# A change to a kernel

A Trainium2 kernel in Tile. Each change is traced through the code before it is run; then its result is given, and at the end why.

## The inputs

From the reference program:

~~~python
D_MODEL = 1024
BATCH = 1
SEQ = 1024
DEPTH = 1
DSA_PATTERNS = ((128, 1), (512, 4), (2048, 16))
DSA_GROUPS = 3
DSA_HEADS = 8
DSA_HEAD_DIM = 64
DSA_WIDTH = DSA_HEADS * DSA_HEAD_DIM
DSA_BLOCK = 128
ROPE_THETA = 10000.0
GDN_HEADS = 8
GDN_KEY_DIM = 64
GDN_VAL_DIM = 64
GDN_K_WIDTH = GDN_HEADS * GDN_KEY_DIM
GDN_V_WIDTH = GDN_HEADS * GDN_VAL_DIM
GDN_CONV = 4
GDN_CHUNK = 64
NORM_EPS = 1e-6
IN_SIZES = (
    DSA_GROUPS * 3 * DSA_WIDTH,
    DSA_WIDTH,
    2 * GDN_K_WIDTH + GDN_V_WIDTH,
    GDN_V_WIDTH,
    GDN_HEADS,
    GDN_HEADS,
    D_MODEL,
    D_MODEL,
)
IN_WIDTH = sum(IN_SIZES)
kernel_name = 'hybrid_dilated_attn_gated_deltanet_block'
_drawn_inputs = setup_inputs
def setup_inputs(seed: int = 0) -> dict:
    key = jax.random.key(seed)
    ks = jax.random.split(key, 12)
    f32 = jnp.float32
    x = jax.random.normal(ks[0], (BATCH, SEQ, D_MODEL), f32)
    norm_w = 1.0 + 0.05 * jax.random.normal(ks[1], (DEPTH, D_MODEL), f32)
    w_in = jax.random.normal(ks[2], (DEPTH, D_MODEL, IN_WIDTH), f32) * D_MODEL ** -0.5
    conv_w = jax.random.normal(ks[3], (DEPTH, GDN_CONV, 2 * GDN_K_WIDTH + GDN_V_WIDTH), f32) * GDN_CONV ** -0.5
    a_log = jnp.log(jax.random.uniform(ks[4], (DEPTH, GDN_HEADS), f32, 1.0, 16.0))
    dt_bias = 0.5 * jax.random.normal(ks[5], (DEPTH, GDN_HEADS), f32)
    gdn_norm_w = 1.0 + 0.05 * jax.random.normal(ks[6], (DEPTH, GDN_VAL_DIM), f32)
    w_up_a = jax.random.normal(ks[7], (DEPTH, DSA_WIDTH, D_MODEL), f32) * DSA_WIDTH ** -0.5
    w_up_b = jax.random.normal(ks[8], (DEPTH, GDN_V_WIDTH, D_MODEL), f32) * GDN_V_WIDTH ** -0.5
    w_out = jax.random.normal(ks[9], (DEPTH, D_MODEL, D_MODEL), f32) * D_MODEL ** -0.5
    final_norm_w = 1.0 + 0.05 * jax.random.normal(ks[10], (D_MODEL,), f32)
    return {'x': x, 'norm_w': norm_w, 'w_in': w_in, 'conv_w': conv_w, 'a_log': a_log,
            'dt_bias': dt_bias, 'gdn_norm_w': gdn_norm_w, 'w_up_a': w_up_a, 'w_up_b': w_up_b,
            'w_out': w_out, 'final_norm_w': final_norm_w}
def setup_inputs(seed=0):
    import zlib
    import numpy as np
    out = dict(_drawn_inputs(seed))
    spreads = {}
    factors = {'gdn_norm_w': 3.654}
    for name, (base, spread) in spreads.items():
        noise = np.random.default_rng([zlib.crc32(name.encode()), seed]).standard_normal(out[name].shape)
        drawn = base * np.exp(spread * noise) if base else spread * noise
        out[name] = jnp.asarray(drawn.astype(out[name].dtype))
    for name, factor in factors.items():
        out[name] = (out[name] * factor).astype(out[name].dtype)
    return out
~~~

## The kernel

This version passes the check below. Parts that the changes do not touch are left out, as marked.

~~~python
from contextlib import ExitStack
import numpy as np
import concourse.bass as bass
import concourse.tile as tile
from concourse import mybir
from concourse._compat import with_exitstack
F32 = mybir.dt.float32
F16 = mybir.dt.float16
BF16 = mybir.dt.bfloat16
AF = mybir.ActivationFunctionType
ALU = mybir.AluOpType
AX = mybir.AxisListType
PSUM = bass.MemoryType.PSUM
S = 1024
D = 1024
KT = 8
EPS = 1e-6
H_SCALE = 16.0
W_SCALE = 256.0
P_SCALE = 1.0 / (H_SCALE * W_SCALE)
NEG = -1.0e30
U_ATT = 0
U_GDN = 18
U_Z = 24
U_GATE = 28
N_UNITS = 36
RUNS = 32
SOLVE_LATER = 1500
ATT_LEAD = 6
ATT_PACE = (2, 2, 1)
ATT_PACE_LAST = (2, 1, 1)
V_LAG = 14
K_LAG = 4
PACE = (3, 2, 3)
def att_unit(g, hs, what):
    return U_ATT + (g * 2 + hs) * 3 + what
def gdn_unit(hb, what):
    return U_GDN + hb * 3 + what
@with_exitstack
def hybrid_block(ctx: ExitStack, tc: tile.TileContext, A, dbg=None):
    nc = tc.nc
    V, SC, PE, GP = nc.vector, nc.scalar, nc.tensor, nc.gpsimd
    def dump(name, ap):
        if dbg and name in dbg:
            nc.sync.dma_start(out=dbg[name], in_=ap)
    def STT(out, in0, scalar, in1, op0, op1, eng=None):
        (eng or V).scalar_tensor_tensor(out, in0, scalar, in1, op0=op0, op1=op1)
    def TT(out, in0, in1, op, eng=None):
        (eng or V).tensor_tensor(out, in0, in1, op)
    ctx.enter_context(tc.manual_schedule(engines={nc.tensor.engine}))
    base = ctx.enter_context(tc.tile_pool(name="base", bufs=1))
    ps = ctx.enter_context(tc.tile_pool(name="ps", bufs=1, space=PSUM))
    def bank(tag, bufs):
        return ps.tile([128, 512], F32, name=f"ps_{tag}", tag=tag, bufs=bufs)
    start = [ctx.enter_context(ExitStack()) for _ in range(2)]
    wst = ctx.enter_context(tc.tile_pool(name="wst", bufs=1))
    sp = start[0].enter_context(tc.tile_pool(name="start", bufs=1))
    spr = start[1].enter_context(tc.tile_pool(name="startr", bufs=1, side="right"))
    xs = [(sp if i < 2 else spr).tile([128, KT, 256], F32, name=f"xs{i}") for i in range(4)]
    def load_x(i):
        for c in range(2):
            nc.sync.dma_start(out=xs[i][:, 4 * c:4 * c + 4], in_=A["xT"][i, :, 4 * c:4 * c + 4])
    load_x(0)
    cons = base.tile([128, A["cons"].shape[1]], F32, name="cons")
    nc.sync.dma_start(out=cons, in_=A["cons"])
    off = [0]
    def part(n):
        off[0] += n
        return cons[:, off[0] - n:off[0]]
    ident = part(128)
    later = part(128)
    upto = part(128)
    ones = part(128)
    half_ind = part(2)
# ... lines 75 to 81 left out
    hide_b = base.tile([128, 64], BF16, name="hide_b")
    ident_b = base.tile([128, 128], BF16, name="ident_b")
    cw = base.tile([128, 12, 4], F32, name="cw")
# ... lines 85 to 87 left out
    epsc = base.tile([128, 1], F32, name="epsc")
    V.memset(epsc, EPS)
    onec = base.tile([128, 1], F32, name="onec")
    V.memset(onec, 1.0)
    h_hi = base.tile([128, KT, S], F16, name="h_hi", tag="h_hi")
    h_lo = base.tile([128, KT, S], F16, name="h_lo", tag="h_lo")
    nw16 = base.tile([128, KT], F32, name="nw16")
    V.tensor_scalar(nw16, normw, H_SCALE, None, op0=ALU.mult)
    first = base.tile([128, 1], F32, name="first")
    SC.activation(first, epsc, AF.Sqrt)
    def load_w(src, c, n=256, eng=None):
        st = wst.tile([128, 4, n], F32, name="wstage", tag="wstage", bufs=2)
        (eng or nc.gpsimd).dma_start(out=st, in_=src[:, 4 * c:4 * c + 4])
        return st
    def w_hi(st, hi, c):
        SC.activation(hi[:, 4 * c:4 * c + 4], st, AF.Copy, scale=W_SCALE)
    def w_lo(st, hi, lo, c):
        STT(lo[:, 4 * c:4 * c + 4], st, W_SCALE, hi[:, 4 * c:4 * c + 4], ALU.mult, ALU.subtract)
    def split_w(src, hi, lo):
        for c in range(2):
            with tc.high_priority():
                st = load_w(src, c, hi.shape[2])
                w_hi(st, hi, c)
                w_lo(st, hi, lo, c)
    def unit_tiles():
        return [wst.tile([128, KT, 256], F16, name=n, tag=n, bufs=2) for n in ("whi", "wlo")]
    def load_unit(src):
        with tc.high_priority():
            hi, lo = unit_tiles()
        split_w(src, hi, lo)
        return hi, lo
    def mm3_steps(out, w, mov, ks=range(KT), first=True, last=True):
        wh, wl = w
        mh, ml = mov
        ks = list(ks)
        for i, k in enumerate(ks):
            PE.matmul(out, lhsT=wh(k), rhs=mh(k), start=first and i == 0, stop=False, skip_group_check=True)
            PE.matmul(out, lhsT=wh(k), rhs=ml(k), start=False, stop=False, skip_group_check=True)
            PE.matmul(out, lhsT=wl(k), rhs=mh(k), start=False, stop=last and i == len(ks) - 1,
                      skip_group_check=True)
            yield
    def mm3(*a, **kw):
        for _ in mm3_steps(*a, **kw):
            pass
    def proj(w, ct, hf, out):
        hi, lo = w
        p = bank("mm", 3)
        cs, ts = slice(ct * 128, ct * 128 + 128), slice(hf * 512, hf * 512 + 512)
        n = 0
        for _ in mm3_steps(p, (lambda k: hi[:, k, cs], lambda k: lo[:, k, cs]),
                           (lambda k: h_hi[:, k, ts], lambda k: h_lo[:, k, ts])):
            n += 1
            if n == KT:
                out(p)
            yield
    class Feed:
        def __init__(self):
            self.units, self.done, self.cur, self.late, self.now = [], set(), None, [], 0
        def add(self, name, src, gen):
            self.units.append((name, src, gen))
        def later(self, n, fn):
            self.late.append((self.now + n, fn))
        def step(self):
            if self.cur is None:
                if len(self.done) == len(self.units):
                    return False
                _, src, gen = self.units[len(self.done)]
                self.cur, self.left = gen(load_unit(src)), RUNS
            next(self.cur)
            self.left -= 1
            if self.left == 0:
                assert next(self.cur, "end") == "end"
                self.done.add(self.units[len(self.done)][0])
                self.cur = None
            self.now += 1
            due = [fn for n, fn in self.late if n <= self.now]
            self.late = [x for x in self.late if x[0] > self.now]
            for fn in due:
                fn()
            return True
        def tick(self, n, limit=None):
            for _ in range(n):
                if limit in self.done or not self.step():
                    break
        def until(self, name):
            while name not in self.done:
                assert self.step()
        def run(self, main, limit=None):
            for n in main:
                self.tick(n, limit)
    feed = Feed()
    rr = base.tile([128, 8], F32, name="rr")
    diag = base.tile([128, 2, 128], F32, name="diag", tag="diag", bufs=1)
    def add_squares(i, acc, c):
        eng = V if i == 0 else GP
        for k in (4 * c, 4 * c + 2):
            dst = acc if k == 0 else sp.tile([128, 2, 256], F32, name="sq", tag="sq", bufs=2)
            SC.activation(dst, xs[i][:, k:k + 2], AF.Square)
            if k:
                TT(acc, acc, dst, ALU.add, eng)
        if c:
            TT(acc[:, 0], acc[:, 0], acc[:, 1], ALU.add, eng)
    def new_acc():
        return sp.tile([128, 2, 256], F32, name="acc", tag="acc", bufs=1)
    def rstd(i, acc):
        pr = bank("G", 2)
        for tt in range(2):
            PE.matmul(pr[:, tt:tt + 1], lhsT=acc[:, 0, tt * 128:tt * 128 + 128], rhs=ones[:, 0:1],
                      start=(tt == 0), stop=True, skip_group_check=True)
        r = rr[:, 2 * i:2 * i + 2]
        SC.activation(r, pr[:, 0:2], AF.Sqrt, bias=epsc, scale=1.0 / D)
        V.reciprocal(r, r)
        TT(diag, ident[:, None, :].to_broadcast([128, 2, 128]), r[:, :, None].to_broadcast([128, 2, 128]), ALU.mult)
    def spread(i):
        pb = bank("G", 2)
        PE.matmul(pb[:, :256], lhsT=ones, rhs=diag.rearrange("p a b -> p (a b)"), start=True, stop=True)
        return pb
    def scale_x(i, pb, c, eng=None):
        for k in range(4 * c, 4 * c + 4):
            x = xs[i][:, k]
            STT(x, x, nw16[:, k:k + 1], pb[:, :256], ALU.mult, ALU.mult, eng)
    def split_h(i, c, n=4):
        for k in range(4 * c, 4 * c + 4, n):
            x, hl = xs[i][:, k:k + n], [h[:, k:k + n, i * 256:i * 256 + 256] for h in (h_hi, h_lo)]
            SC.copy(hl[0], x)
            TT(hl[1], x, hl[0], ALU.subtract)
    def quarter(p, w, ct, i):
        cs, ts = slice(ct * 128, ct * 128 + 128), slice(i * 256, i * 256 + 256)
        mm3(p[:, i % 2 * 256:i % 2 * 256 + 256], (lambda k: w[0][:, k, cs], lambda k: w[1][:, k, cs]),
            (lambda k: h_hi[:, k, ts], lambda k: h_lo[:, k, ts]), first=(i % 2 == 0))
    src = [A["w"][att_unit(2, 0, i)] for i in range(2)]
# ... lines 219 to 251 left out
        for ct in range(2):
# ... lines 253 to 274 left out
    o4 = ctx.enter_context(tc.tile_pool(name="o4", bufs=1))
    oT = {}
    def new_oT(br, ct, pool):
        oT[br, ct] = pool.tile([128, S], F32, name=f"oT{br}{ct}", tag=f"oT{br}", bufs=5)
    dram = {}
# ... lines 280 to 282 left out
    kp_ = ctx.enter_context(ExitStack())
    kp = kp_.enter_context(tc.tile_pool(name="keys", bufs=1, side="right"))
    kT = [kp.tile([128, 16, 64], F32, name=f"kT{c}") for c in range(4)]
    att = ctx.enter_context(ExitStack())
    ap = att.enter_context(tc.tile_pool(name="att", bufs=1, side="right"))
    ropex = ctx.enter_context(ExitStack())
    ropex.enter_context(tc.tile_pool(name="gap", bufs=1)).tile([128, 512], F32, name="gap")
    rp = ropex.enter_context(tc.tile_pool(name="rope", bufs=1))
    tabs = rp.tile([128, 2, S], F32, name="tabs")
    nc.sync.dma_start(out=tabs, in_=A["tabs"])
    amask = ap.tile([128, 384], F32, name="amask")
    nc.sync.dma_start(out=amask, in_=A["amask"])
    DIL = (1, 4, 8)
    def rope_evict(p, ct, offset=None):
        with tc.high_priority(offset=offset):
            x = rp.tile([128, 512], F32, name="rx", tag=f"rx{ct}", bufs=2)
            SC.copy(x, p)
        return x
    def rope_half(g, pt, hf, ab, offset=0):
        d = DIL[g]
        ts = slice(hf * 512, hf * 512 + 512)
        with tc.high_priority(offset=offset):
            cos, sin = tabs[:, 0, ts], tabs[:, 1, ts]
            for n, (u, v, op) in (("A", (0, 1, ALU.subtract)), ("B", (1, 0, ALU.add))):
                t1 = rp.tile([128, 512], F32, name="rt1", tag="rt1", bufs=1)
                t2 = rp.tile([128, 512], F32, name="rt2", tag="rt2", bufs=1)
                TT(t1, ab[u], cos, ALU.mult)
                TT(t2, ab[v], sin, ALU.mult)
                o = rp.tile([128, 512], F32, name="ro", tag="ro", bufs=2)
# ... lines 312 to 318 left out
    def rope_out(pt, pieces):
        with tc.high_priority():
            for name, dst in pieces:
                for hd in range(4):
                    for o in dst(hd):
                        nc.sync.dma_start(out=o, in_=pt[name][32 * hd:32 * hd + 32])
    def rope_tiles():
        return {n: rp.tile([128, S], F16, name=f"pc{n}", tag=f"pc{n}", bufs=1) for n in ("Ah", "Al", "Bh", "Bl")}
    def rope_unit(g, tiles, what):
        def gen(w):
            pt = rope_tiles()
            pieces = pieces_of(tiles(), what)
            for hf in range(2):
                ab = []
                def out(p):
                    ab.append(rope_evict(p, len(ab)))
                    if len(ab) == 2:
                        rope_half(g, pt, hf, ab)
                        if hf == 1:
                            rope_out(pt, pieces)
                for ct in range(2):
                    yield from proj(w, ct, hf, out)
        return gen
    def rope_first(g, ws, pieces):
        pts = [rope_tiles(), {}]
        for n in "AB":
            both = ap.tile([128, 2, S], F16, name=f"pk{n}", tag="Vh" if n == "A" else "Vl", bufs=2)
# ... lines 346 to 348 left out
        ab = [q, [bank("S", 2), bank("S", 2)]]
# ... lines 350 to 356 left out
    def qk_tiles():
        return (ap.tile([128, 4, S], F16, name="Qs", tag="Qs", bufs=2),
                ap.tile([128, 4, S], F16, name="Ks", tag="Ks", bufs=2),
                ap.tile([128, 2, S], F16, name="Kl", tag="Kl", bufs=2))
    def pieces_of(tiles, what):
        Q, K, Kl = tiles[:3]
        def qrow(base_even, base_odd):
            return lambda hd: [Q[b:b + 32, hd] for b in [base_even if hd % 2 == 0 else base_odd]]
        if what == 0:
            return [("Ah", qrow(0, 64)), ("Bh", qrow(32, 96)), ("Al", qrow(64, 0)), ("Bl", qrow(96, 32))]
        return [
            ("Ah", lambda hd: [K[0:32, hd], K[64:96, hd]]),
            ("Bh", lambda hd: [K[32:64, hd], K[96:128, hd]]),
            ("Al", lambda hd: [Kl[64 * (hd % 2):64 * (hd % 2) + 32, hd // 2]]),
            ("Bl", lambda hd: [Kl[64 * (hd % 2) + 32:64 * (hd % 2) + 64, hd // 2]]),
        ]
    def tok(g, h, k, j):
        if g == 0:
            return h[:, k, j * 128:j * 128 + 128]
        if g == 1:
            return h[:, k].rearrange("p (n r) -> p r n", r=4)[:, j // 2, 128 * (j % 2):128 * (j % 2) + 128]
        return h[:, k].rearrange("p (n r) -> p r n", r=8)[:, j]
    def v_unit(g, tiles):
        def gen(w):
            wh, wl = w
            Vh = ap.tile([128, 8, 256], F16, name="Vh", tag="Vh", bufs=2)
            Vl = ap.tile([128, 8, 256], F16, name="Vl", tag="Vl", bufs=2)
            tiles().extend([Vh, Vl])
            for jj in range(4):
                p = bank("mm", 3)
                for u in range(2):
                    j = 2 * jj + u
                    for i, _ in enumerate(mm3_steps(
                            p[:, u * 256:u * 256 + 256], (lambda k: tok(g, h_hi, k, j), lambda k: tok(g, h_lo, k, j)),
                            (lambda k: wh[:, k], lambda k: wl[:, k]), first=(u == 0))):
                        if u == 1 and i == KT - 1:
                            with tc.high_priority():
                                vh = Vh[:, 2 * jj:2 * jj + 2].rearrange("p a b -> p (a b)")
                                vl = Vl[:, 2 * jj:2 * jj + 2].rearrange("p a b -> p (a b)")
                                SC.activation(vh, p, AF.Copy, scale=H_SCALE * P_SCALE)
                                STT(vl, p, H_SCALE * P_SCALE, vh, ALU.mult, ALU.subtract)
                        if i % 2:
                            yield
        return gen
    cexp = 0.125 / (H_SCALE * H_SCALE)
    def att_run(g, hs, ts, pace):
# ... lines 403 to 405 left out
        def blocks(j):
            if g == 2:
                return [j]
            first = j == 0 if g == 0 else j % 2 == 0
            return [j] if first else [j - 1, j]
        def scores(s):
# ... lines 412 to 415 left out
            if par == 0:
                osbs[j] = ap.tile([128, 264], F32, name="osb", tag="osb", bufs=3)
# ... lines 418 to 429 left out
            P = ap.tile([128, 2, 256], F32, name="sm", tag="sm", bufs=2)
# ... lines 431 to 439 left out
        def turn(s):
            nk = len(blocks(steps[s][0]))
            P = Ps.pop(s)
# ... lines 443 to 448 left out
            th = ap.tile([128, 512], F16, name="th", tag="th", bufs=2)
            tl = ap.tile([128, 512], F16, name="tl", tag="tl", bufs=2)
# ... lines 451 to 497 left out
    def combine(hs, j, osb):
        rows = slice(j * 128, j * 128 + 128)
        og = ap.tile([128, 2, 264], F32, name="og", tag="og", bufs=2)
        for i, g in enumerate((1, 2)):
            nc.sync.dma_start(out=og[:, i], in_=dram[g, hs][rows])
        md = ap.tile([128, 3, 8], F32, name="md", tag="md", bufs=2)
        V.tensor_copy(md[:, 0], osb[:, 256:264])
        V.tensor_copy(md[:, 1:3], og[:, :, 256:264])
        sml = ap.tile([128, 3, 4], F32, name="sml", tag="sml", bufs=2)
        f = ap.tile([128, 3, 4], F32, name="f", tag="f", bufs=2)
        mx = ap.tile([128, 3, 4], F32, name="mx", tag="mx", bufs=2)
# ... lines 509 to 511 left out
        SC.activation(f, sml, AF.Exp, scale=-1.0)
# ... lines 513 to 517 left out
        def hv(x):
            return x.rearrange("p (h v) -> p h v", v=64)
        for i, src in ((1, og[:, 0, :256]), (2, og[:, 1, :256]), (0, osb[:, :256])):
            TT(hv(src), hv(src), f[:, i, :, None].to_broadcast([128, 4, 64]), ALU.mult)
        acc = ap.tile([128, 256], F32, name="acc", tag="acc", bufs=2)
        TT(acc, og[:, 0, :256], og[:, 1, :256], ALU.add)
        TT(acc, acc, osb[:, :256], ALU.add)
        def turn_out():
            pt = bank("G", 2)
            for c in range(2):
                PE.transpose(pt[:, c * 128:c * 128 + 128], acc[:, c * 128:c * 128 + 128], ident)
            for c in range(2):
                SC.copy(oT["a", 2 * hs + c][:, rows], pt[:, c * 128:c * 128 + 128])
        return turn_out
    wba = wst.tile([128, 4, 256], F32, name="wba", tag="wstage", bufs=2)[:, 0, :128].rearrange("p (k c) -> p k c", c=16)
    nc.gpsimd.dma_start(out=wba, in_=A["w_ba"])
    wbas = base.tile([128, KT, 32], F16, name="wbas", tag="diag", bufs=1)
    SC.activation(wbas[:, :, 0:16], wba, AF.Copy, scale=W_SCALE)
    STT(wbas[:, :, 16:32], wba, W_SCALE, wbas[:, :, 0:16], ALU.mult, ALU.subtract)
    sig = {}
    gsp = {}
    gpool = [rp, "ro"]
    def gate_unit(i, out):
        br, u = ("a", i) if i < 4 else ("b", i - 4)
        def gen(w):
            for c in range(2):
                for hf in range(2):
                    def take(p):
                        with tc.high_priority():
                            out(br, 2 * u + c, hf, p)
                    yield from proj(w, c, hf, take)
        feed.add(("gate", i), A["w"][U_GATE + i], gen)
    def gate_spill(br, dt, hf, p):
        if hf == 0:
            gsp[br, dt] = tc.dram_tile([128, S], F32, name=f"gsp{br}{dt}")
        t = gpool[0].tile([128, 512], F32, name="gst", tag=gpool[1], bufs=2)
        SC.activation(t, p, AF.Tanh, scale=0.5 * P_SCALE)
        nc.sync.dma_start(out=gsp[br, dt][:, hf * 512:hf * 512 + 512], in_=t)
    def gate_keep(pool, tag, bufs):
        def f(br, dt, hf, p):
            if hf == 0:
                sig[br, dt] = pool().tile([128, S], F32, name=f"sg{br}{dt}", tag=tag, bufs=bufs)
            SC.activation(sig[br, dt][:, hf * 512:hf * 512 + 512], p, AF.Tanh, scale=0.5 * P_SCALE)
        return f
    sets = [(g, hs) for g in (2, 1, 0) for hs in range(2)]
    tiles = {}
    def tiles_of(s):
        def get():
            if s not in tiles:
                tiles[s] = list(qk_tiles())
            return tiles[s]
        return get
    for s in sets:
        src = [A["w"][att_unit(*s, i)] for i in range(3)]
# ... lines 572 to 591 left out
    pp_ = pctx.enter_context(tc.tile_pool(name="gpre", bufs=1))
    gpool[:] = pp_, "gst"
    def conv_unit(hb, what, dst_of, then=None):
        def gen(w):
            for c in range(2):
                cidx = 4 * what + 2 * hb + c
                dst = dst_of(c)
                last = []
                for hf in range(2):
                    def take(p):
                        with tc.high_priority():
                            xc = pp_.tile([128, 515], F32, name="xc", tag="xc", bufs=2)
                            if hf == 0:
                                V.memset(xc[:, 0:3], 0.0)
                            else:
                                V.tensor_copy(xc[:, 0:3], last[0][:, 512:515])
                            SC.copy(xc[:, 3:515], p)
                            a = pp_.tile([128, 512], F32, name="ca", tag="ca", bufs=2)
                            SC.activation(a, p, AF.Copy, scale=cw[:, cidx, 3:4])
                            for j in (2, 1, 0):
                                STT(a, xc[:, j:j + 512], cw[:, cidx, j:j + 1], a, ALU.mult, ALU.add)
                            th = pp_.tile([128, 512], F32, name="cth", tag="cth", bufs=1)
                            SC.activation(th, a, AF.Tanh)
                            STT(dst[:, 8 * hf:8 * hf + 8].rearrange("p c i -> p (c i)"), th, 1.0, a,
                                ALU.add, ALU.mult)
                        last.append(xc)
                        if hf == 1 and then:
                            then(c, dst)
                    yield from proj(w, c, hf, take)
# ... lines 621 to 623 left out
    for hb in range(2):
        conv_unit(hb, 1, lambda c, hb=hb: kT[2 * hb + c])
    ba = pp_.tile([128, 8, 16], F32, name="ba")
# ... lines 627 to 638 left out
    beta = kp.tile([128, 8, 8], F32, name="beta")
    gg = kp.tile([128, 8, 8], F32, name="gg")
    tmpa = pp_.tile([128, 8, 8], F32, name="tmpa")
    SC.activation(beta, ba[:, :, 0:8], AF.Exp, scale=-1.0)
    V.tensor_scalar(beta, beta, 1.0, None, op0=ALU.add)
# ... lines 644 to 646 left out
    SC.activation(tmpa, tmpa, AF.Exp, scale=-1.0)
    SC.activation(tmpa, tmpa, AF.Ln, bias=onec)
    STT(gg, gg, 0.0, tmpa, ALU.max, ALU.add)
    ea = pp_.tile([128, 8], F32, name="ea")
    SC.activation(ea, alog, AF.Exp)
    STT(gg, gg, -1.0, ea[:, None, :].to_broadcast([128, 8, 8]), ALU.mult, ALU.mult)
    eG = kp.tile([128, 8, 8], F32, name="eG")
    eGl = kp.tile([128, 8, 8], F32, name="eGl")
    dec = kp.tile([128, 8, 2, 4], F32, name="dec")
# ... lines 656 to 660 left out
    gx = pp_.tile([128, 8, 2, 8], F32, name="gx")
    for c2 in range(2):
        V.tensor_scalar(gx[:, :, c2], gg, half_ind[:, c2:c2 + 1], None, op0=ALU.mult)
    ones64 = pp_.tile([128, 64], F32, name="ones64")
# ... lines 665 to 676 left out
    for ct in range(4):
        dump(f"oTa{ct}", oT["a", ct])
    att.close()
    gctx = ctx.enter_context(ExitStack())
    gp = gctx.enter_context(tc.tile_pool(name="gdn", bufs=1, side="right"))
    p2_ = pctx.enter_context(tc.tile_pool(name="gpre2", bufs=1))
    def bc(x, n):
        return x[..., None].to_broadcast(list(x.shape) + [n])
    qT = [gp.tile([128, 16, 64], F32, name=f"qT{c}") for c in range(4)]
    E = [gp.tile([128, 8, 2, 2, 64], F32, name=f"E{hb}") for hb in range(2)]
    MT = [gp.tile([128, 8, 2, 2, 64], F32, name=f"MT{hb}") for hb in range(2)]
    Rv = gp.tile([128, 8, 8, 64], F32, name="Rv")
    kss = gp.tile([128, 8, 8], F32, name="kss")
    qss = gp.tile([128, 8, 8], F32, name="qss")
    rk = gp.tile([128, 8, 8], F32, name="rk")
    rq = gp.tile([128, 8, 8], F32, name="rq")
    brk = gp.tile([128, 8, 8], F32, name="brk")
    bgk = gp.tile([128, 8, 8], F32, name="bgk")
    def rnorm(dst, ssum, post):
        tt = p2_.tile([128, 8, 4], F32, name="rn", tag="rn", bufs=2)
        SC.activation(tt, ssum, AF.Sqrt, bias=epsc)
        V.reciprocal(dst, tt)
        if post != 1.0:
            V.tensor_scalar(dst, dst, post, None, op0=ALU.mult)
    def heads_h2(x):
        return x.rearrange("p t (q e) -> p t e q", e=2)
    def decay(hb):
        gh = heads_h2(gg[:, :, 4 * hb:4 * hb + 4])
        for t in range(8):
            gm = p2_.tile([128, 2, 2, 64], F32, name="gm", tag="gm", bufs=2)
            TT(gm, bc(gh[:, t], 64), upto64[:, None, None, :].to_broadcast([128, 2, 2, 64]), ALU.mult)
            p = bank("G", 2)
            PE.matmul(p[:, :256], lhsT=later, rhs=gm.rearrange("p a b c -> p (a b c)"), start=True, stop=False)
            PE.matmul(p[:, :256], lhsT=ident_b, rhs=hide_b[:, None, :].to_broadcast([128, 4, 64]),
                      start=False, stop=True)
            SC.activation(E[hb][:, t].rearrange("p a b c -> p (a b c)"), p[:, :256], AF.Exp)
            feed.tick(2)
    def sumsq(hb, src, dst):
        for t in range(8):
            p = bank("G", 2)
            for c in range(2):
                PE.transpose(p[:, c * 128:c * 128 + 128],
                             src[2 * hb + c][:, 2 * t:2 * t + 2].rearrange("p c i -> p (c i)"), ident)
            sq = p[:, :256].rearrange("p (h c) -> p h c", c=64)
            SC.activation(sq, sq, AF.Square)
            V.tensor_reduce(dst[:, t, 4 * hb:4 * hb + 4], sq, AX.X, ALU.add)
            feed.tick(1)
    def pairs(hb, src, dst):
        for t0 in (0, 4):
            for h2 in range(2):
                p = bank("G", 2)
                rows = slice(64 * h2, 64 * h2 + 64)
                for tt in range(4):
                    for c in range(2):
                        for c2 in range(2):
                            ch = 2 * (t0 + tt) + c2
                            o = (tt * 2 + c) * 64
                            PE.matmul(p[64 * c2:64 * c2 + 64, o:o + 64], lhsT=kT[2 * hb + c][rows, ch],
                                      rhs=src[2 * hb + c][rows, ch], start=(tt == 0 and c == 0), stop=True,
                                      skip_group_check=True)
                fl = lambda x: x[:, t0:t0 + 4, h2].rearrange("p t q i -> p t (q i)")
                TT(fl(dst), p.rearrange("p (t m) -> p t m", t=4), fl(E[hb]), ALU.mult)
                feed.tick(2)
    def keys_side(hb):
        hsl = slice(4 * hb, 4 * hb + 4)
        sumsq(hb, kT, kss)
        rnorm(rk[:, :, hsl], kss[:, :, hsl], 1.0)
        TT(brk[:, :, hsl], rk[:, :, hsl], beta[:, :, hsl], ALU.mult)
        TT(bgk[:, :, hsl], brk[:, :, hsl], eG[:, :, hsl], ALU.mult)
        pack = p2_.tile([128, 2, 8, 4], F32, name="pack", tag="pack", bufs=1)
        for i, x in enumerate((brk, rk)):
            V.tensor_copy(pack[:, i].rearrange("p t (e q) -> p t e q", e=2), heads_h2(x[:, :, hsl]))
        pairs(hb, kT, MT[hb])
        m_d = tc.dram_tile([4, 32, 32, 32], F32, name=f"m_d{hb}")
        for kb in range(4):
            b = kb % 2
            nc.sync.dma_start(out=m_d[kb].rearrange("n j i -> j n i"),
                              in_=MT[hb][32 * kb:32 * kb + 32].rearrange("p t e q i -> p (t e q) i")[:, :, 32 * b:32 * b + 32])
        feed.tick(4)
        pp = bank("G", 2)
        PE.transpose(pp[0:64, 0:128], pack.rearrange("p a t h -> p (a t h)"), ident)
        packT = p2_.tile([64, 128], F32, name="packT", tag="packT", bufs=1)
        SC.copy(packT, pp[0:64, 0:128])
        sc_d = tc.dram_tile([2, 4, 32, 32], F32, name=f"sc_d{hb}")
        for i in range(2):
            nc.sync.dma_start(out=sc_d[i].rearrange("k n i -> n k i"),
                              in_=packT[32 * i:32 * i + 32].rearrange("p (k i) -> p k i", i=32))
        bsc = p2_.tile([128, 2, 32], F32, name="bsc", tag="bsc", bufs=2)
        nc.sync.dma_start(out=bsc, in_=sc_d.rearrange("a k n i -> (k n) a i"))
        return m_d, bsc
    def solve(hb, m_d, bsc):
        As = p2_.tile([128, 32, 32], F32, name="As", tag="As", bufs=1)
# ... lines 769 to 771 left out
        X = p2_.tile([128, 32, 32], F32, name="X", tag="X", bufs=1)
        GP.memset(X, 0.0)
        GP.memset(X.rearrange("p a b -> p (a b)")[:, ::33], 1.0)
        for k in range(31):
            n = 31 - k
            tmp = p2_.tile([128, 256], F32, name="stmp", tag="stmp", bufs=1)
# ... lines 778 to 781 left out
        T1 = p2_.tile([128, 32, 32], F32, name="T1", tag="As", bufs=1)
# ... lines 783 to 789 left out
    def merge(hb, u_d, t_d):
        U = MT[hb]
        T1p = p2_.tile([128, 8, 4, 32], F32, name="T1p", tag="T1p", bufs=1)
# ... lines 793 to 799 left out
        def left(t):
# ... lines 801 to 807 left out
            Y = p2_.tile([128, 4, 32], F32, name="Y", tag="Y", bufs=2)
# ... lines 809 to 814 left out
        def right(t, Y):
            pu = bank("O", 1)
            for h in range(4):
                for c2 in range(2):
                    r = 64 * c2
                    PE.matmul(pu[r:r + 32, h * 32:h * 32 + 32], lhsT=Y[r + 32:r + 64, h],
                              rhs=U[r + 32:r + 64, t, h // 2, h % 2, 32:64],
                              start=(h == 0), stop=True, skip_group_check=True)
            for c2 in range(2):
                r = slice(64 * c2, 64 * c2 + 32)
                SC.copy(U[r, t, :, :, 32:64], pu[r, :128].rearrange("p (e q i) -> p e q i", e=2, q=2))
        Y = None
        for t in range(9):
# ... lines 828 to 832 left out
            Y = nY
    def values(hb):
        def then(c, vT):
            h0 = 4 * hb + 2 * c
            def turn(t0):
                p = bank("O", 1)
                for tt in range(4):
                    PE.transpose(p[:, tt * 128:tt * 128 + 128],
                                 vT[:, 2 * (t0 + tt):2 * (t0 + tt) + 2].rearrange("p c i -> p (c i)"), ident)
                TT(Rv[:, t0:t0 + 4, h0:h0 + 2], p.rearrange("p (t h v) -> p t h v", t=4, v=64),
                   bc(beta[:, t0:t0 + 4, h0:h0 + 2], 64), ALU.mult)
            feed.later(V_LAG, lambda: turn(0))
            feed.later(V_LAG + 3, lambda: turn(4))
        conv_unit(hb, 2, lambda c: p2_.tile([128, 16, 64], F32, name="vT", tag="vT", bufs=2), then)
    for hb in range(2):
        values(hb)
        gate_unit(3 + hb, gate_spill)
    for hb in range(2):
        conv_unit(hb, 0, lambda c, hb=hb: qT[2 * hb + c])
    gate_unit(5, gate_spill)
    side, solved = [], []
    for hb in range(2):
        decay(hb)
    for hb in range(2):
# ... lines 857 to 859 left out
        with tc.high_priority(offset=-SOLVE_LATER):
# ... lines 861 to 863 left out
    for hb in range(2):
        feed.until(("gdn", hb, 0))
        if hb:
            merge(1, *solved[1])
        else:
            feed.tick(K_LAG)
        pairs(hb, qT, E[hb])
        sumsq(hb, qT, qss)
        rnorm(rq[:, :, 4 * hb:4 * hb + 4], qss[:, :, 4 * hb:4 * hb + 4], 0.125)
    feed.until(("gate", 5))
    assert not feed.late
    at, U = E, MT
    pctx.close()
    cctx = ctx.enter_context(ExitStack())
    cp = cctx.enter_context(tc.tile_pool(name="chain", bufs=1, side="right"))
    fp = ctx.enter_context(tc.tile_pool(name="fin", bufs=1))
    fpb = ctx.enter_context(tc.tile_pool(name="finb", bufs=1))
    osp = {}
    zs = {}
    def z_unit(br, u, take):
        def gen(w):
            for c in range(2):
                for hf in range(2):
                    def out(p):
                        take(br, 2 * u + c, hf, p)
                    yield from proj(w, c, hf, out)
        feed.add(("z", br, u), A["w"][U_Z + 2 * (br == "b") + u], gen)
    def z_silu(out, p):
        with tc.high_priority():
            th = fp.tile([128, 512], F32, name="zt", tag="zt", bufs=1)
            SC.activation(th, p, AF.Tanh, scale=0.5 * P_SCALE)
            STT(out, th, 1.0, p, ALU.add, ALU.mult)
    def z_now(br, ct, hf, p):
        ts = slice(hf * 512, hf * 512 + 512)
        gate = fp.tile([128, 512], F32, name="zs", tag="zs", bufs=2)
        z_silu(gate, p)
        STT(gate, gate, 0.5 * P_SCALE * H_SCALE, oT[br, ct][:, ts], ALU.mult, ALU.mult)
        if hf == 0:
            osp[br, ct] = o4.tile([128, 2, S], F16, name=f"os{br}{ct}", tag=f"oT{br}", bufs=5)
        n = osp[br, ct]
        SC.copy(n[:, 0, ts], gate)
        TT(n[:, 1, ts], gate, n[:, 0, ts], ALU.subtract)
    def z_keep(br, ct, hf, p):
        if hf == 0:
            zs[ct] = fpb.tile([128, S], F32, name=f"zb{ct}", tag="oTb", bufs=5)
        z_silu(zs[ct][:, hf * 512:hf * 512 + 512], p)
# ... lines 910 to 913 left out
    Sb = cp.tile([128, 4, 128], F32, name="Sb")
    V.memset(Sb, 0.0)
    oss = gp.tile([128, 8, 8], F32, name="oss")
    ob = Rv
    def pv(x):
        return x.rearrange("p (h v) -> p h v", v=64)
    for t in range(8):
# ... lines 921 to 924 left out
        kdec = cp.tile([128, 8, 64], F32, name="kdec", tag="kdec", bufs=1)
        TT(kdec, pv(pkt), bc(eGl[:, t], 64), ALU.mult)
        oq = cp.tile([128, 8, 64], F32, name="oq", tag="oq", bufs=1)
        vn = cp.tile([128, 8, 64], F32, name="vn", tag="vn", bufs=2)
        for c2 in range(2):
# ... lines 930 to 939 left out
            z = cp.tile([128, 8, 64], F32, name="z", tag="z", bufs=1)
# ... lines 941 to 969 left out
        sq = cp.tile([128, 8, 64], F32, name="gsq2", tag="gsq2", bufs=1)
        SC.activation(sq, ob[:, t], AF.Square)
        V.tensor_reduce(oss[:, t], sq, AX.X, ALU.add)
    fac = gp.tile([128, 8, 8], F32, name="fac")
    TT(fac, rq, rq, ALU.mult)
    STT(fac, fac, 1.0 / 64.0, oss, ALU.mult, ALU.mult)
    SC.activation(fac, fac, AF.Sqrt, bias=epsc)
    V.reciprocal(fac, fac)
    TT(fac, fac, rq, ALU.mult)
    dram["ob"] = tc.dram_tile([S, 512], F32, name="ob_d")
    for t in range(8):
        TT(ob[:, t], ob[:, t], bc(fac[:, t], 64), ALU.mult)
        nc.sync.dma_start(out=dram["ob"][t * 128:t * 128 + 128], in_=ob[:, t].rearrange("p h v -> p (h v)"))
    feed.until(("z", "b", 1))
    cctx.close()
    gctx.close()
    kp_.close()
    fp2 = ctx.enter_context(tc.tile_pool(name="fin2", bufs=1))
    NR = 9
    for i in (6, 7):
        gate_unit(i, gate_keep(lambda: fp2, "sgk", 4))
    ots = []
    def load_ob(hf):
        for t in range(4 * hf, 4 * hf + 4):
            ot = fp2.tile([128, 512], F32, name="ot", tag="ot", bufs=4)
            nc.sync.dma_start(out=ot, in_=dram["ob"][t * 128:t * 128 + 128])
            ots.append(ot)
    load_ob(0)
    feed.until(("gate", 6))
    for hf in range(2):
        if hf:
            load_ob(1)
            for br, dt in sorted(gsp, key=lambda x: x[::-1]):
                sig[br, dt] = fp2.tile([128, S], F32, name=f"sg{br}{dt}", tag="sg2", bufs=NR)
                nc.sync.dma_start(out=sig[br, dt], in_=gsp[br, dt])
        for ct in range(4):
            ts = slice(hf * 512, hf * 512 + 512)
            p = bank("G", 2)
            for t in range(4):
                PE.transpose(p[:, t * 128:t * 128 + 128], ots[4 * hf + t][:, ct * 128:ct * 128 + 128], ident)
            STT(zs[ct][:, ts], p, gnw, zs[ct][:, ts], ALU.mult, ALU.mult)
            n = osp["b", ct] if ("b", ct) in osp else fpb.tile([128, 2, S], F16, name=f"osb{ct}", tag="oTb", bufs=5)
            osp["b", ct] = n
            sc = 0.5 * P_SCALE * H_SCALE
            SC.activation(n[:, 0, ts], zs[ct][:, ts], AF.Copy, scale=sc)
            STT(n[:, 1, ts], zs[ct][:, ts], sc, n[:, 0, ts], ALU.mult, ALU.subtract)
            feed.tick(3)
    feed.until(("gate", 7))
    m_hi = base.tile([128, KT, S], F16, name="m_hi", tag="h_hi")
    m_lo = base.tile([128, KT, S], F16, name="m_lo", tag="h_lo")
    wo_hi = fp2.tile([128, KT, D], F16, name="wo_hi")
    wo_lo = fp2.tile([128, KT, D], F16, name="wo_lo")
    for u in range(4):
        wh, wl = load_unit(A["w_up"][u])
        if u == 2:
            for uu in range(4):
                cs = slice(uu * 256, uu * 256 + 256)
                split_w(A["w_out"][uu], wo_hi[:, :, cs], wo_lo[:, :, cs])
        for c in range(2):
            dt = 2 * u + c
            cs = slice(c * 128, c * 128 + 128)
            for hf in range(2):
                ts = slice(hf * 512, hf * 512 + 512)
                for bi, br in enumerate("ab"):
                    p = bank("S", 2) if bi == 0 else bank("mm", 3)
                    mm3(p, (lambda k: wh[:, k, cs], lambda k: wl[:, k, cs]),
                        (lambda k: osp[br, k - 4 * bi][:, 0, ts], lambda k: osp[br, k - 4 * bi][:, 1, ts]),
                        ks=range(4 * bi, 4 * bi + 4))
                    with tc.high_priority():
                        STT(sig[br, dt][:, ts], sig[br, dt][:, ts], 1.0, p, ALU.add, ALU.mult)
                with tc.high_priority():
                    m = sig["a", dt][:, ts]
                    TT(m, m, sig["b", dt][:, ts], ALU.add)
                    sc = 0.5 * P_SCALE * H_SCALE
                    SC.activation(m_hi[:, dt, ts], m, AF.Copy, scale=sc)
                    STT(m_lo[:, dt, ts], m, sc, m_hi[:, dt, ts], ALU.mult, ALU.subtract)
    fw = fp2.tile([128, D], F32, name="fw")
    nc.sync.dma_start(out=fw, in_=A["fnw"])
    for t in range(8):
        tk = slice(t * 128, t * 128 + 128)
        xr = fp2.tile([128, D], F32, name="xr", tag="sg2", bufs=NR)
        nc.sync.dma_start(out=xr, in_=A["x"][tk])
        ss = fp2.tile([128, 4], F32, name="ss", tag="ss", bufs=2)
        junk = fp2.tile([128, 512], F32, name="junk", tag="sg2", bufs=NR)
# ... lines 1054 to 1065 left out
def _constants():
# ... lines 1067 to 1082 left out
    sc = H_SCALE * P_SCALE
    tabs = np.stack([np.tile(np.cos(ang).T, (4, 1)), np.tile(np.sin(ang).T, (4, 1))], axis=1) * sc
# ... lines 1085 to 1092 left out
    units = []
# ... lines 1094 to 1102 left out
    for hb in range(2):
# ... lines 1104 to 1109 left out
def _layout(x, norm_w, w_in, conv_w, a_log, dt_bias, gdn_norm_w, w_up_a, w_up_b, w_out, final_norm_w):
# ... lines 1111 to 1114 left out
    cons = np.concatenate([
# ... lines 1116 to 1120 left out
        np.tile(np.asarray(gdn_norm_w)[0], 2).reshape(128, 1),
# ... lines 1122 to 1124 left out
    up = np.concatenate([np.asarray(w_up_a)[0], np.asarray(w_up_b)[0]], axis=0)
# ... lines 1126 to 1138 left out
def kernel(**inputs):
    import concourse.bacc as _bacc
    from concourse.bass_utils import run_bass_kernel_spmd as _run
    arrays = _layout(**inputs)
    nc = _bacc.Bacc("TRN2", target_bir_lowering=False, num_devices=1)
    aps = {n: nc.dram_tensor(f"in_{n}", a.shape, mybir.dt.from_np(a.dtype), kind="ExternalInput").ap()
           for n, a in arrays.items()}
    aps["out"] = nc.dram_tensor("out_0", (S, D), F32, kind="ExternalOutput").ap()
    with tile.TileContext(nc) as tc:
        hybrid_block(tc, aps)
    r = _run(nc, [{f"in_{n}": a for n, a in arrays.items()}], core_ids=[0])
    return r.results[0]["out_0"].reshape(1, S, D)
~~~

## The check

Each version is built for the chip and then run in the instruction-level simulator with its race detector on. The run must end, and the outputs must be finite and agree with the reference within bounds. A version can fail by a data race, a semaphore race, a deadlock, NaN or inf, wrong values, a read of memory that it has not written, or a refusal by the build. The simulator fills memory that was never written with NaN and refuses most reads of bytes that still belong to an earlier tile. Tile gives a tile its slot at its first write; tiles of one tag take their slots in the order in which the code first writes them, while other ready work may be reordered; a deadlock over slots is found when the kernel is built.

## Change 1, to the kernel above

~~~diff
--- before.py
+++ after.py
@@ -26,12 +26,14 @@
 N_UNITS = 36
 RUNS = 32
 SOLVE_LATER = 1500
+FETCH = (8, 14)
 ATT_LEAD = 6
 ATT_PACE = (2, 2, 1)
 ATT_PACE_LAST = (2, 1, 1)
 V_LAG = 14
 K_LAG = 4
 PACE = (3, 2, 3)
+OB_LAG = 12
 def att_unit(g, hs, what):
     return U_ATT + (g * 2 + hs) * 3 + what
 def gdn_unit(hb, what):
@@ -103,19 +105,8 @@
         SC.activation(hi[:, 4 * c:4 * c + 4], st, AF.Copy, scale=W_SCALE)
     def w_lo(st, hi, lo, c):
         STT(lo[:, 4 * c:4 * c + 4], st, W_SCALE, hi[:, 4 * c:4 * c + 4], ALU.mult, ALU.subtract)
-    def split_w(src, hi, lo):
-        for c in range(2):
-            with tc.high_priority():
-                st = load_w(src, c, hi.shape[2])
-                w_hi(st, hi, c)
-                w_lo(st, hi, lo, c)
     def unit_tiles():
         return [wst.tile([128, KT, 256], F16, name=n, tag=n, bufs=2) for n in ("whi", "wlo")]
-    def load_unit(src):
-        with tc.high_priority():
-            hi, lo = unit_tiles()
-        split_w(src, hi, lo)
-        return hi, lo
     def mm3_steps(out, w, mov, ks=range(KT), first=True, last=True):
         wh, wl = w
         mh, ml = mov
@@ -143,16 +134,34 @@
     class Feed:
         def __init__(self):
             self.units, self.done, self.cur, self.late, self.now = [], set(), None, [], 0
+            self.w, self.fetched = {}, []
         def add(self, name, src, gen):
             self.units.append((name, src, gen))
         def later(self, n, fn):
             self.late.append((self.now + n, fn))
+        def split(self, st, hi, lo, c):
+            w_hi(st, hi, c)
+            w_lo(st, hi, lo, c)
+        def fetch(self, src, tiles, at):
+            for c in range(2):
+                with tc.high_priority():
+                    st = load_w(src, c)
+                if at:
+                    self.later(at[c], lambda st=st, c=c: self.split(st, *tiles, c))
+                else:
+                    self.split(st, *tiles, c)
+        def prefetch(self, i, at):
+            if i < len(self.units) and i not in self.w:
+                self.w[i] = unit_tiles()
+                self.fetch(self.units[i][1], self.w[i], at)
         def step(self):
             if self.cur is None:
                 if len(self.done) == len(self.units):
                     return False
-                _, src, gen = self.units[len(self.done)]
-                self.cur, self.left = gen(load_unit(src)), RUNS
+                i = len(self.done)
+                self.prefetch(i, None)
+                self.cur, self.left = self.units[i][2](self.w[i]), RUNS
+            self.prefetch(len(self.done) + 1, FETCH if self.left > FETCH[1] else None)
             next(self.cur)
             self.left -= 1
             if self.left == 0:
@@ -686,8 +695,6 @@
     E = [gp.tile([128, 8, 2, 2, 64], F32, name=f"E{hb}") for hb in range(2)]
     MT = [gp.tile([128, 8, 2, 2, 64], F32, name=f"MT{hb}") for hb in range(2)]
     Rv = gp.tile([128, 8, 8, 64], F32, name="Rv")
-    kss = gp.tile([128, 8, 8], F32, name="kss")
-    qss = gp.tile([128, 8, 8], F32, name="qss")
     rk = gp.tile([128, 8, 8], F32, name="rk")
     rq = gp.tile([128, 8, 8], F32, name="rq")
     brk = gp.tile([128, 8, 8], F32, name="brk")
@@ -711,16 +718,16 @@
                       start=False, stop=True)
             SC.activation(E[hb][:, t].rearrange("p a b c -> p (a b c)"), p[:, :256], AF.Exp)
             feed.tick(2)
-    def sumsq(hb, src, dst):
-        for t in range(8):
-            p = bank("G", 2)
-            for c in range(2):
-                PE.transpose(p[:, c * 128:c * 128 + 128],
-                             src[2 * hb + c][:, 2 * t:2 * t + 2].rearrange("p c i -> p (c i)"), ident)
-            sq = p[:, :256].rearrange("p (h c) -> p h c", c=64)
-            SC.activation(sq, sq, AF.Square)
-            V.tensor_reduce(dst[:, t, 4 * hb:4 * hb + 4], sq, AX.X, ALU.add)
-            feed.tick(1)
+    def sumsq(hb, src, space):
+        p = bank("G", 2)
+        for c in range(2):
+            sq = space(c)
+            SC.activation(sq, src[2 * hb + c].rearrange("p c i -> p (c i)"), AF.Square)
+            feed.tick(2)
+            for t in range(8):
+                PE.matmul(p[:, 4 * t + 2 * c:4 * t + 2 * c + 2], lhsT=sq[:, t * 128:t * 128 + 128], rhs=half_ind,
+                          start=(c == 0 and t == 0), stop=True, skip_group_check=True)
+        return p[:, :32].rearrange("p (t h) -> p t h", h=4)
     def pairs(hb, src, dst):
         for t0 in (0, 4):
             for h2 in range(2):
@@ -739,8 +746,8 @@
                 feed.tick(2)
     def keys_side(hb):
         hsl = slice(4 * hb, 4 * hb + 4)
-        sumsq(hb, kT, kss)
-        rnorm(rk[:, :, hsl], kss[:, :, hsl], 1.0)
+        kss = sumsq(hb, kT, lambda c: Rv[:, 4 * hb + 2 * c:4 * hb + 2 * c + 2].rearrange("p t h v -> p (t h v)"))
+        rnorm(rk[:, :, hsl], kss, 1.0)
         TT(brk[:, :, hsl], rk[:, :, hsl], beta[:, :, hsl], ALU.mult)
         TT(bgk[:, :, hsl], brk[:, :, hsl], eG[:, :, hsl], ALU.mult)
         pack = p2_.tile([128, 2, 8, 4], F32, name="pack", tag="pack", bufs=1)
@@ -868,8 +875,8 @@
         else:
             feed.tick(K_LAG)
         pairs(hb, qT, E[hb])
-        sumsq(hb, qT, qss)
-        rnorm(rq[:, :, 4 * hb:4 * hb + 4], qss[:, :, 4 * hb:4 * hb + 4], 0.125)
+        qss = sumsq(hb, qT, lambda c: p2_.tile([128, S], F32, name="qsq", tag="vT", bufs=2))
+        rnorm(rq[:, :, 4 * hb:4 * hb + 4], qss, 0.125)
     feed.until(("gate", 5))
     assert not feed.late
     at, U = E, MT
@@ -911,6 +918,8 @@
         z_unit("a", u, z_now)
     for u in range(2):
         z_unit("b", u, z_keep)
+    gpool[:] = fp, "gst"
+    gate_unit(6, gate_spill)
     Sb = cp.tile([128, 4, 128], F32, name="Sb")
     V.memset(Sb, 0.0)
     oss = gp.tile([128, 8, 8], F32, name="oss")
@@ -976,73 +985,68 @@
     SC.activation(fac, fac, AF.Sqrt, bias=epsc)
     V.reciprocal(fac, fac)
     TT(fac, fac, rq, ALU.mult)
-    dram["ob"] = tc.dram_tile([S, 512], F32, name="ob_d")
     for t in range(8):
         TT(ob[:, t], ob[:, t], bc(fac[:, t], 64), ALU.mult)
-        nc.sync.dma_start(out=dram["ob"][t * 128:t * 128 + 128], in_=ob[:, t].rearrange("p h v -> p (h v)"))
-    feed.until(("z", "b", 1))
-    cctx.close()
-    gctx.close()
-    kp_.close()
-    fp2 = ctx.enter_context(tc.tile_pool(name="fin2", bufs=1))
-    NR = 9
-    for i in (6, 7):
-        gate_unit(i, gate_keep(lambda: fp2, "sgk", 4))
-    ots = []
-    def load_ob(hf):
-        for t in range(4 * hf, 4 * hf + 4):
-            ot = fp2.tile([128, 512], F32, name="ot", tag="ot", bufs=4)
-            nc.sync.dma_start(out=ot, in_=dram["ob"][t * 128:t * 128 + 128])
-            ots.append(ot)
-    load_ob(0)
-    feed.until(("gate", 6))
+    feed.tick(OB_LAG)
     for hf in range(2):
-        if hf:
-            load_ob(1)
-            for br, dt in sorted(gsp, key=lambda x: x[::-1]):
-                sig[br, dt] = fp2.tile([128, S], F32, name=f"sg{br}{dt}", tag="sg2", bufs=NR)
-                nc.sync.dma_start(out=sig[br, dt], in_=gsp[br, dt])
         for ct in range(4):
             ts = slice(hf * 512, hf * 512 + 512)
             p = bank("G", 2)
             for t in range(4):
-                PE.transpose(p[:, t * 128:t * 128 + 128], ots[4 * hf + t][:, ct * 128:ct * 128 + 128], ident)
+                PE.transpose(p[:, t * 128:t * 128 + 128],
+                             ob[:, 4 * hf + t, 2 * ct:2 * ct + 2].rearrange("p h v -> p (h v)"), ident)
             STT(zs[ct][:, ts], p, gnw, zs[ct][:, ts], ALU.mult, ALU.mult)
             n = osp["b", ct] if ("b", ct) in osp else fpb.tile([128, 2, S], F16, name=f"osb{ct}", tag="oTb", bufs=5)
             osp["b", ct] = n
             sc = 0.5 * P_SCALE * H_SCALE
             SC.activation(n[:, 0, ts], zs[ct][:, ts], AF.Copy, scale=sc)
             STT(n[:, 1, ts], zs[ct][:, ts], sc, n[:, 0, ts], ALU.mult, ALU.subtract)
-            feed.tick(3)
-    feed.until(("gate", 7))
+            feed.tick(2)
+    feed.until(("gate", 6))
+    cctx.close()
+    gctx.close()
+    kp_.close()
+    fp2 = ctx.enter_context(tc.tile_pool(name="fin2", bufs=1))
+    NR = 10
+    gate_unit(7, gate_keep(lambda: fp2, "sgk", 2))
+    for br, dt in sorted(gsp, key=lambda x: x[::-1]):
+        sig[br, dt] = fp2.tile([128, S], F32, name=f"sg{br}{dt}", tag="sg2", bufs=NR)
+        nc.sync.dma_start(out=sig[br, dt], in_=gsp[br, dt])
     m_hi = base.tile([128, KT, S], F16, name="m_hi", tag="h_hi")
     m_lo = base.tile([128, KT, S], F16, name="m_lo", tag="h_lo")
     wo_hi = fp2.tile([128, KT, D], F16, name="wo_hi")
     wo_lo = fp2.tile([128, KT, D], F16, name="wo_lo")
+    def up_unit(u):
+        def gen(w):
+            wh, wl = w
+            for c in range(2):
+                dt = 2 * u + c
+                cs = slice(c * 128, c * 128 + 128)
+                if u < 2:
+                    uu = 2 * u + c
+                    us = slice(uu * 256, uu * 256 + 256)
+                    feed.fetch(A["w_out"][uu], [wo_hi[:, :, us], wo_lo[:, :, us]], (10, 13))
+                for hf in range(2):
+                    ts = slice(hf * 512, hf * 512 + 512)
+                    for bi, br in enumerate("ab"):
+                        p = bank("S", 2) if bi == 0 else bank("mm", 3)
+                        for i, _ in enumerate(mm3_steps(
+                                p, (lambda k: wh[:, k, cs], lambda k: wl[:, k, cs]),
+                                (lambda k: osp[br, k - 4 * bi][:, 0, ts], lambda k: osp[br, k - 4 * bi][:, 1, ts]),
+                                ks=range(4 * bi, 4 * bi + 4))):
+                            if i == 3:
+                                STT(sig[br, dt][:, ts], sig[br, dt][:, ts], 1.0, p, ALU.add, ALU.mult)
+                            if i == 3 and bi:
+                                m = sig["a", dt][:, ts]
+                                TT(m, m, sig["b", dt][:, ts], ALU.add)
+                                sc = 0.5 * P_SCALE * H_SCALE
+                                SC.activation(m_hi[:, dt, ts], m, AF.Copy, scale=sc)
+                                STT(m_lo[:, dt, ts], m, sc, m_hi[:, dt, ts], ALU.mult, ALU.subtract)
+                            yield
+        feed.add(("up", u), A["w_up"][u], gen)
     for u in range(4):
-        wh, wl = load_unit(A["w_up"][u])
-        if u == 2:
-            for uu in range(4):
-                cs = slice(uu * 256, uu * 256 + 256)
-                split_w(A["w_out"][uu], wo_hi[:, :, cs], wo_lo[:, :, cs])
-        for c in range(2):
-            dt = 2 * u + c
-            cs = slice(c * 128, c * 128 + 128)
-            for hf in range(2):
-                ts = slice(hf * 512, hf * 512 + 512)
-                for bi, br in enumerate("ab"):
-                    p = bank("S", 2) if bi == 0 else bank("mm", 3)
-                    mm3(p, (lambda k: wh[:, k, cs], lambda k: wl[:, k, cs]),
-                        (lambda k: osp[br, k - 4 * bi][:, 0, ts], lambda k: osp[br, k - 4 * bi][:, 1, ts]),
-                        ks=range(4 * bi, 4 * bi + 4))
-                    with tc.high_priority():
-                        STT(sig[br, dt][:, ts], sig[br, dt][:, ts], 1.0, p, ALU.add, ALU.mult)
-                with tc.high_priority():
-                    m = sig["a", dt][:, ts]
-                    TT(m, m, sig["b", dt][:, ts], ALU.add)
-                    sc = 0.5 * P_SCALE * H_SCALE
-                    SC.activation(m_hi[:, dt, ts], m, AF.Copy, scale=sc)
-                    STT(m_lo[:, dt, ts], m, sc, m_hi[:, dt, ts], ALU.mult, ALU.subtract)
+        up_unit(u)
+    feed.until(("up", 3))
     fw = fp2.tile([128, D], F32, name="fw")
     nc.sync.dma_start(out=fw, in_=A["fnw"])
     for t in range(8):
~~~

### Trace

1. Hunks in order.
 - `FETCH = (8, 14)` and `OB_LAG = 12` are new constants.
 - `split_w` and `load_unit` go. `Feed` gains `split`, `fetch` and `prefetch`, which touch tags `wstage` (2), `whi` (2) and `wlo` (2).
 - `kss` and `qss` leave the `gdn` pool.
 - `sumsq` becomes a square plus matmuls against `half_ind` into one "G" bank. Its scratch is `Rv` for the keys and tag `vT` for the queries.
 - Gate 6 is spilled through a new tag `gst` in `fp`.
 - The DRAM trip of `ob` goes; transposes read `ob` directly.
 - `fin2` opens later: `ot` goes, `sgk` drops from 4 to 2, `NR` rises from 9 to 10.
 - The up projection becomes feed units, with the `w_out` splits inside.

2. Prefetch counts. On the first step of unit i, `self.left` is 32, so `prefetch(i+1, FETCH)` allocates both weight tiles, issues two DMAs and queues splits at now+8 and now+14. The first trip splits c=0 after step 8 and c=1 after step 14; unit i+1 begins after step 32. If a unit is added late, `self.left > FETCH[1]` needs at least 15 steps left, and the split lands on the 14th. With 14 or fewer left, `at` is None and the split is immediate. The last unit finds `i < len(self.units)` false, and `self.prefetch(i, None)` catches it later. Weights are therefore always emitted before their readers.

3. Can `whi` and `wlo` lock? Unit i+1 takes the slot of unit i-1, whose 32 steps of matmuls were all issued earlier in TensorE's fixed order. Its split waits on those, and unit i's matmuls do not wait on that split. There is no cycle.

4. Does `assert not feed.late` still hold? During gate 5, the last unit then added, no successor is prefetched. Gate 5's own splits came due inside the previous unit. The printed `V_LAG` turns of `values(1)` end within 17 steps of that unit. The assertion holds.

5. Do the up units exhaust `wstage`? On step 1 of up 0, `prefetch` writes st1 and st2 (splits at +8, +14), and then the generator's `feed.fetch` asks for st3 and st4 (splits at +10, +13). st3 needs st1 or st2 released; the split at +8 frees st1. st4 then needs st2 or st3 released. The split of st2 depends on its own DMA and on the old `whi` slot, never on st3 or st4. The c=1 call comes on step 17 and its splits land after steps 26 and 29. The generator yields 2·2·2·4 = 32 times, equal to `RUNS`. After up 1 all four `w_out` quarters are written. No cycle appears.

6. `m_hi = base.tile(... tag="h_hi")` now precedes the matmuls of gate 7, which still read `h_hi`. Is that a read of lost data? The slot passes at the first write, which is the `SC.activation(m_hi...)` of up 0, emitted after all 32 steps of gate 7. The release depends on those readers.

7. `sumsq` arithmetic. `sq` is [128, 1024] and `lhsT=sq[:, t*128:...]` is 128 by 128. `half_ind` is [128, 2], so the output is 128 tokens by 2 at columns 4t+2c: 0–1 for t=0, c=0; 18–19 for t=4, c=1; 30–31 for t=7, c=1. The view "p (t h)" with h=4 gives the head order (c, half) of the former transposes. Only t=0, c=0 has `start`. Per the Trainium skill's PSUM page, that clears the bits of the whole bank on the written quadrants, so later disjoint columns overwrite. The contents of `half_ind` are set in left-out lines; its use as `half_ind[:, c2:c2 + 1]` to mask `gg` by chunk half matches partition halves. ScalarE reading this PSUM in `rnorm` is legal. Between the two c passes the feed holds other tags, and "G" has two banks.

8. Who else writes `Rv` while it is scratch? `keys_side(hb)` squares into `Rv[:, 4hb+2c : +2]`, all heads. The `turn` in `values` writes `Rv[:, t0:t0+4, h0:h0+2]` as the feed runs. A turn emitted before a square would be overwritten by it, silently. Let L be the steps of earlier units left when `decay(0)` begins. The decays tick 2·8·2 = 32. If lines 857–859 hold no feed call, the squares of hb=0 come at ticks 32 and 34. Each `keys_side` ticks 4+8+4 = 16, so on that condition the squares of hb=1 come at 48 and 50. The first values unit reaches c=0, hf=1 at L+16, so `turn(0)` runs at L+30 and `turn(4)` at L+33. With L=0, `turn(0)` is lost to the square at 32 and `turn(4)` to the one at 48. With L of 18 or more, on that condition, every square precedes every turn. L depends on the left-out tail of the last attention run, and the ticks of the squares on lines 857–859, where a feed call may also stand. It is not settled by printed lines; this stays an open risk of wrong values.

9. Query scratch: `qsq` is [128, 1024] F32, the same 4096 bytes as `vT`. The vT readers were emitted before the query units ended, and each matmul reads `sq` before the next tile of the tag. It closes.

10. `ob` direct. `ob[:, 4*hf+t, 2*ct:2*ct+2]` is heads 2ct and 2ct+1, the former columns ct·128 to ct·128+127. `gctx` now closes after these reads. `zs[ct]` must exist: the feed order is z a0, a1, b0, b1, gate 6. The chain's ticks are left out, but `PACE` sums to 8, and 8 per half over 16 halves is 128 = 4 units. `OB_LAG` 12 plus 8·2 = 16 leaves 4 of gate 6, ended by `feed.until(("gate", 6))`.

11. Gates. Spills 0–6 give a0–a7 and b0–b5, 14 tiles; `sgk` holds b6 and b7. `sg2` has 10 slots, loaded in dt order and freed in dt order by the up units. The waiting loads, of later dt, need only tiles of earlier dt released, so no ring closes. The `fp` pool grows by 4 KiB during the chain; that total cannot be formed from printed lines, while `fin2` shrinks.

12. Weighing. The prefetch, tag reuse and final projection close. The riskiest new access is the key square in `Rv` against `turn`; it passes if about 18 feed steps remain before the values units, which no printed line denies or proves. Second is the extra 4 KiB in `fp`. The forecast leans to a pass, with wrong values as the main alternative.

Verdict before the run: it passes the check (chance of passing: 62 in 100).

### Result

The version passed the check.

## Why change 1 passed

A near version read memory that it had not written, or went out of bounds:

~~~text
RuntimeError: Attempt to read data for sbuf tensor whi_6483 (id: 727) accessed memory that's potentially conflicting with
  - whi_5288 (line 109, id: 589)
~~~

From that version to this one:

~~~diff
--- before.py
+++ after.py
@@ -151,8 +151,8 @@
                 else:
                     self.split(st, *tiles, c)
-        def prefetch(self, i):
+        def prefetch(self, i, at):
             if i < len(self.units) and i not in self.w:
                 self.w[i] = unit_tiles()
-                self.fetch(self.units[i][1], self.w[i], FETCH if i else None)
+                self.fetch(self.units[i][1], self.w[i], at)
         def step(self):
             if self.cur is None:
@@ -160,8 +160,7 @@
                     return False
                 i = len(self.done)
-                self.prefetch(i)
+                self.prefetch(i, None)
                 self.cur, self.left = self.units[i][2](self.w[i]), RUNS
-            if self.left == RUNS:
-                self.prefetch(len(self.done) + 1)
+            self.prefetch(len(self.done) + 1, FETCH if self.left > FETCH[1] else None)
             next(self.cur)
             self.left -= 1
~~~

The likeliest place to break is a unit whose weights were not fetched ahead. When gate 5 is the last unit added, no successor exists, so the next unit begins without an entry in `self.w`. In this version `self.prefetch(i, None)` reaches `self.split(st, *tiles, c)` at once, so both halves of `whi` and `wlo` are emitted before `next(self.cur)` issues the first matmul.

The near version used `FETCH if i else None`. For any such unit except the first, the splits went to `self.later` with lags 8 and 14, while its matmuls began on step 1 and read `wh(0)`. That tile had no emitted write yet. The message fits: `whi_6483` was read over bytes conflicting with an earlier `whi_5288`. It names the two tiles but not the unit.

The second hunk also asks for the successor on every step, not only when `self.left == RUNS`. A successor added mid-unit gets lagged splits only if `self.left > FETCH[1]`: with 15 steps left the second split lands after the 14th, and otherwise it is immediate. The rule, from the code, is that a split must be emitted before the first matmul that reads it. The message shows the cost of breaking it.

On a chip. No chip run of this version is shown, and a pass in the simulator leaves that open.

The trace in hindsight. Step 2 decided it, and it holds. Step 8 is off by one: "`turn(0)` runs at L+30 and `turn(4)` at L+33". The eviction falls inside the 16th step, while `now` is L+15, so the turns come after steps L+29 and L+32. Its "With L of 18 or more" is too low for a second reason, which the step missed: in `sumsq` a `feed.tick(2)` stands between each square and the matmuls that read it, so a turn in that gap overwrites the scratch before it is read. If lines 857–859 hold no feed call, the last square comes at tick 50 and its matmuls after tick 52, so L+32 must exceed 52 and L must be 21 or more.

The result settles step 8's open doubt for this schedule: no lost `Rv` values beyond the bounds. It also settles the 4 KiB of `fp`, which fit. Step 8 rested on the left-out lines before `decay`, and step 10's "8 per half over 16 halves is 128" was a guess about the chain's left-out ticks.

To carry over. When weight loading is split into a fetch and a delayed conversion, check the path where a unit starts without having been fetched ahead: its conversion must be emitted before its first matmul.
